# A change to a kernel

A Trainium2 kernel in raw Bass. Each change is traced through the code before it is run; then its result is given, and at the end why.

## The inputs

From the reference program:

~~~python
D_MODEL = 1024
BATCH = 1
SEQ = 256
DEPTH = 1
N_META = 16
D_SSD = D_MODEL
D_CONF = D_MODEL
D_MIX = D_SSD + D_CONF
SSD_HEADDIM = 64
SSD_HEADS = D_SSD // SSD_HEADDIM
SSD_GROUPS = 4
SSD_HPG = SSD_HEADS // SSD_GROUPS
SSD_STATE = 128
SSD_CONV = 4
SSD_CHUNK = 128
D_XBC = D_SSD + 2 * SSD_GROUPS * SSD_STATE
CONF_KERNEL = 31
D_IN = D_SSD + D_XBC + SSD_HEADS + 2 * D_CONF
PEER_HEADS = 8
PEER_NKEYS = 128
PEER_EXPERTS = PEER_NKEYS * PEER_NKEYS
PEER_DKEY = 256
PEER_TOPK = 16
PEER_BLOCK = 256
EPS = 1e-5
DEPTH_2 = 2
CHUNK = 64
Q_BLOCK = 128
N_MIXERS = 3
NEG_INF = -1e30
REL_BUCKETS = 32
REL_MAX_DIST = 128
REL_HEADS = 16
D_FF = 2816
A_HEADS = 8
A_HD = 64
A_VD = 2 * A_HD
B_HEADS = 16
B_Q_RANK = 256
B_KV_RANK = 256
B_VD = 64
IDX_HEADS = 8
IDX_DIM = 64
TOPK_MAX = 256
C_Q_HEADS = 16
C_KV_HEADS = 2
C_GROUP = C_Q_HEADS // C_KV_HEADS
C_HD = 64
WINDOW = 128
WINDOW_CHUNKS = -(-WINDOW // CHUNK)
C_BEHIND = WINDOW_CHUNKS * CHUNK
_drawn_inputs = setup_inputs
def setup_inputs(seed=0):
    out = dict(first_inputs(seed))
    for name, value in second_inputs(seed + 1).items():
        if name != "x":
            out[name + "_2"] = value
    return out
def setup_inputs(seed=0):
    import zlib
    import numpy as np
    out = dict(_drawn_inputs(seed))
    spreads = {}
    factors = {'ssd_D': 2.938, 'conf_ln_b': 2.92, 'b_q_norm_2': 8.0}
    for name, (base, spread) in spreads.items():
        noise = np.random.default_rng([zlib.crc32(name.encode()), seed]).standard_normal(out[name].shape)
        drawn = base * np.exp(spread * noise) if base else spread * noise
        out[name] = __import__('jax').numpy.asarray(drawn.astype(out[name].dtype))
    for name, factor in factors.items():
        out[name] = (out[name] * factor).astype(out[name].dtype)
    return out
~~~

## The kernel

This version passes the check below. Parts that the changes do not touch are left out, as marked.

~~~python
from contextlib import ExitStack
import numpy as np
import concourse.bass as bass
from concourse import mybir
F32 = mybir.dt.float32
F32R = mybir.dt.float32r
BF16 = mybir.dt.bfloat16
U32 = mybir.dt.uint32
ALU = mybir.AluOpType
ACT = mybir.ActivationFunctionType
AX = mybir.AxisListType.X
P = 128
D = 1024
KD = D // P
SEQ = 256
META = 16
T = META + SEQ
RING = 4
FF_CHUNKS = 2816 // P
SLOT = KD * P
# ... lines 21 to 26 left out
HEADS = 16
GROUPS = 4
PEER_HEADS = 8
TOPK = 16
KEYS = 128
# ... lines 32 to 35 left out
REL = 528
UW = T + P
BUCKETS = 32
GATED_AT = HEADS * TILE_W + 4 * T + TILE_W + 3 * REL + HEADS * P + HEADS
# ... lines 40 to 51 left out
UNIT0, OUT0, UNITS, SPLIT0 = {}, {}, {}, {}
_u = _o = _v = 0
for _name, _units, _m, _outs, _nb in PHASES:
    UNIT0[_name], OUT0[_name], UNITS[_name], SPLIT0[_name] = _u, _o, _units, _v
# ... lines 56 to 66 left out
    _c += _n
N_VEC = _c
# ... lines 69 to 75 stand in the diff
def shape_constants():
    i = np.arange(P)
    con = np.zeros((P, N_CON), np.float32)
    put = lambda name, m: con.__setitem__((slice(None), slice(CON[name], CON[name] + m.shape[1])), m)
# ... lines 80 to 82 left out
    put("mean_256", np.full((P, P), 1 / 256))
    put("mean_64", (i[:, None] // 64 == i[None, :] // 64) / 64)
    put("mean_128", np.full((P, P), 1 / P))
    put("upper", i[:, None] <= i[None, :])
# ... lines 87 to 94 stand in the diff
    mask = np.concatenate(see, axis=1).astype(np.float32)
    rel = np.arange(REL) - (T - 1)
    n = np.abs(rel)
    half, exact = BUCKETS // 2, BUCKETS // 4
    large = exact + (np.log(np.maximum(n, 1).astype(np.float32) / np.float32(exact))
                     / np.float32(np.log(128 / exact)) * np.float32(half - exact)).astype(np.int32)
    bucket = np.where(rel > 0, half, 0) + np.where(n < exact, n, np.minimum(large, half - 1))
# ... lines 102 to 108 stand in the diff
        def sb(name, shape, dt=F32):
# ... lines 110 to 126 stand in the diff
        sq = sb("sq", [P, KD, T])
        rstd = sb("rstd", [P, T])
        std = sb("std", [P, T])
        with nc.sbuf_tensor("ring_lo", [P, RING, SLOT], F32R) as ring_lo:
# ... lines 131 to 136 left out
        top_i = sb("top_i", [P, 2, TOPK], U32)
        top_a = sb("top_a", [P, 2, TOPK], U32)
        ps = ctx.enter_context(nc.psum_tensor("ps", [P, 8, 512], F32))
        ident = con[:, CON["ident"]:CON["ident"] + P]
        def C(name, n=P):
            return con[:, CON[name]:CON[name] + n]
# ... lines 143 to 149 stand in the diff
        KEY_CHUNKS = [(0, P), (P, P), (2 * P, META)]
        class Carve:
            def __init__(self, base, size):
                self.base, self.at, self.size = base, 0, size
            def __call__(self, *shape):
                n = int(np.prod(shape))
                v = self.base[:, self.at:self.at + n]
                self.at += n
                assert self.at <= self.size, (self.at, self.size)
                if len(shape) == 2:
                    v = v.rearrange("p (a b) -> p a b", b=shape[1])
                elif len(shape) == 3:
                    v = v.rearrange("p (a b c) -> p a b c", b=shape[1], c=shape[2])
                return v
        def bc(v, axis, n):
            shape = list(v.shape)
            shape.insert(axis, n)
            return v.unsqueeze(axis).broadcast_to(shape)
        def at(v, i):
            if isinstance(i, int):
                return v[:, i]
            return v[:, bass.ds(i, 1)].rearrange("p a n -> p (a n)")
        vec_loaded, con_loaded, h_loaded = sem("vec_loaded"), sem("con_loaded"), sem("h_loaded")
        slot_loaded = [sem(f"slot_loaded_{i}") for i in range(RING)]
        unit_done = sem("unit_done")
        acc_free = sem("acc_free")
# ... lines 176 to 183 left out
            def link(ins):
                count[0] += 1
                ins.then_inc(step, 1)
                eng.wait_ge(step, count[0])
# ... lines 188 to 199 left out
        slot_t = sb("slot_t", [P, 3, SEQ])
        onehot = slot_t[0:BUCKETS, :, :].rearrange("p a t -> p (a t)")[:, 0:REL]
        rel_w = slot_t[0:BUCKETS, :, :].rearrange("p a t -> p (a t)")[:, REL:REL + HEADS]
        with nc.sbuf_tensor("mixer_part", [P, P * SEQ - REL - 2 * KD * HEADS], F32):
            with nc.sbuf_tensor("w_dt_hi", [P, KD, HEADS], F32R) as w_dt_hi:
                with nc.sbuf_tensor("w_dt_lo", [P, KD, HEADS], F32R) as w_dt_lo:
                    pass
        with nc.sbuf_tensor("before", [P, GATED_AT], F32):
            with nc.sbuf_tensor("gated_hi", [P, FF_CHUNKS, T], F32R) as gated_hi:
                with nc.sbuf_tensor("gated_lo", [P, FF_CHUNKS, T], F32R) as gated_lo:
                    with nc.sbuf_tensor("o_hi", [P, KD, T], F32R) as o_hi:
                        with nc.sbuf_tensor("o_lo", [P, KD, T], F32R) as o_lo:
                            with nc.sbuf_tensor("w_heads_hi", [P, KD, 8], F32R) as w_heads_hi:
                                with nc.sbuf_tensor("w_heads_lo", [P, KD, 8], F32R) as w_heads_lo:
                                    pass
        big = sb("big", [P, P * SEQ])
        m1 = Carve(big, P * SEQ)
# ... lines 217 to 220 left out
        xbc = m1(16, T)
# ... lines 222 to 224 left out
        conf = mix[:, KD:2 * KD, :]
# ... lines 226 to 231 left out
        b_tok = m1(2, GROUPS * P)
        conv_at = m1.at
        ecs, dec_l = m1(2, 512), m1(2, 512)
        gate_at = m1.at
# ... lines 236 to 241 stand in the diff
        m1.at = gate_at
        gate_std = m1(GROUPS, SEQ)
        m1.at = conv_at
        conv = m1(4, T)
# ... lines 246 to 251 left out
        hid = big[:, :].rearrange("p (i t) -> p i t", t=SEQ)
        m2 = Carve(big, P * SEQ)
        y_tok = m2(2, D)
        m2.at = P * SEQ - HEADS * (SEQ + KEYS + 2 * KEYS)
        q_t = m2(16, SEQ)
        keys_t = m2(16, KEYS)
# ... lines 258 to 273 stand in the diff
        mask = m3(1, TILE_W)
        top = m3.at
# ... lines 276 to 283 left out
        m3.at = GATED_AT + 2 * (FF_CHUNKS + KD) * T
# ... lines 285 to 292 left out
        m3.at = GATED_AT + 2 * (FF_CHUNKS + KD) * T + 2 * KD * 8 + 3 * D
# ... lines 294 to 296 left out
        m3.at = top
# ... lines 298 to 313 left out
        m3.at = turn_at
        pb_odd = m3(2, SOFT_W)
        assert m3.at <= turn_at + T + SEQ + 16 + 4 * SEQ
        m3.at = GATED_AT + 2 * (FF_CHUNKS + KD) * T + 2 * KD * 8
# ... lines 318 to 333 left out
        mean_mm, centred, csq_done, cstd_done, ln_in, mix_ready = [
            sem(n) for n in ("mean_mm", "centred", "csq_done", "cstd_done", "ln_in", "mix_ready")]
# ... lines 336 to 348 stand in the diff
            sem(n) for n in ("rel_loaded", "u_mm", "u_copied", "u_spread", "mask_loaded", "bias_loaded", "bias_ready")]
        silu_ready, gated_ready = sem("silu_ready"), sem("gated_ready")
# ... lines 351 to 365 left out
        b_logits, b_soft_in, b_exp, b_p_ready, b_turned, b_copied, b_o_mm = [
            sem(n) for n in ("b_logits", "b_soft_in", "b_exp", "b_p_ready", "b_turned", "b_copied", "b_o_mm")]
# ... lines 368 to 375 stand in the diff
        def part_high(eng, name, it, c):
            u = UNIT0[name] + c
            eng.wait_ge(slot_loaded[u % RING], (it + (u // RING + 1)) * 16)
            nc.scalar.activation(w_hi[:, u % RING, :], ring[:, u % RING, :], ACT.Copy).then_inc(hi_done, 1)
        def part_low(eng, name, it, c):
            u, v = UNIT0[name] + c, SPLIT0[name] + c
            eng.wait_ge(hi_done, it * 4 + (v + 1))
            eng.tensor_tensor(ring_lo[:, u % RING, :], ring[:, u % RING, :], w_hi[:, u % RING, :].bitcast(F32),
                              ALU.subtract).then_inc(split_done, 1)
# ... lines 385 to 390 left out
        def _(sp):
            def load_unit(name, i, s):
                w = a[name]
# ... lines 394 to 405 stand in the diff
            sp.dma_start(con[:, :], a["con"]).then_inc(con_loaded, 16)
            sp.dma_start(w_dt.rearrange("p k c -> p (k c)"), a["w_dt"]).then_inc(wdt_loaded, 16)
            for s in range(2):
                load_unit("xbc", s, s)
            sp.dma_start(onehot, a["onehot"]).then_inc(rel_loaded, 16)
            sp.dma_start(rel_w, a["rel"]).then_inc(rel_loaded, 16)
# ... lines 412 to 439 stand in the diff
            sp.wait_ge(u_spread, 16)
            skewed = bias_rows[:, P - 1:P - 1 + P * (REL - 1)].rearrange("h (q r) -> q h r", r=REL - 1)
            sp.dma_start(bias[:, :, 0:TILE_1], skewed[:, :, P:P + TILE_1]).then_inc(bias_loaded, 16)
            sp.dma_start(bias[:, :, TILE_1:TILE_W], skewed[:, :, 0:T]).then_inc(bias_loaded, 16)
# ... lines 444 to 447 left out
            for i, (part, n) in enumerate([(p, k) for p, n in (("b_lat", 4), ("b_idx", 1), ("b_uq", 9), ("b_uv", 2))
                                           for k in range(n)]):
                u = UNIT0["b_in"] + i
                sp.wait_ge(unit_done, u - RING + 1)
# ... lines 452 to 459 left out
        def _(pe):
# ... lines 461 to 482 left out
            def normed(c0, c1=T):
                return lambda k: hw_hi[:, k, c0:c1], lambda k: hw_lo[:, k, c0:c1]
# ... lines 485 to 494 left out
            def loop_8(name, parts, n, norm=None, c0=0, first=0, last=None):
                u0, o0 = SPLIT0[name], OUT0[name]
                if not first and not norm:
                    pe.wait_ge(acc_free, o0)
                if norm:
                    for s in range(RING):
                        pe.wait_ge(acc_free, o0 + s - 3)
                        if norm == "ffn1" and s == 0:
                            ffn1_first(u0, acc_bank(s, n), *parts)
                            continue
                        split(u0 + s + 1, s, acc_bank(s, n), *parts, normed_before=8 * NORM[norm] if s == 0 else None)
                        if s == 0:
                            summed_stats(norm, c0)
                with pe.Fori(1 if norm else first, last or UNITS[name] // RING) as it:
                    for s in range(RING):
                        pe.wait_ge(acc_free, it * 4 + (o0 + s - 3))
                        split(it * 4 + (u0 + s + 1), s, acc_bank(s, n), *parts)
# ... lines 512 to 557 left out
                    nc.tensor.matmul(ps[0:n, 4, a0:a0 + HEADS], C("upper")[0:n, 0:n], r, start=True, stop=True)
                    nc.tensor.matmul(ps[0:n, 4, a0 + HEADS:a0 + 2 * HEADS], C("later")[0:n, 0:n], r, start=True, stop=True)
                    last = nc.tensor.matmul(ps[:, 4, a0 + 2 * HEADS:a0 + 3 * HEADS], C("ones")[0:n, :], r, start=True, stop=True)
# ... lines 561 to 607 left out
            def mix_step(i):
# ... lines 609 to 611 left out
                for r in range(4):
                    hd = 4 * g + r
                    p0, c0 = (r % 2) * 64, (1 + r // 2) * P
                    dst = ps[p0:p0 + 64, (7, 3)[i % 2], c0:c0 + P]
# ... lines 616 to 702 left out
            for t in range(2):
                for b in range(4):
                    i = 4 * t + b
                    pe.wait_ge(acc_free, OUT0["query"] + (16 if t else 4 * b + 4))
                    if i >= 2:
                        pe.wait_ge(s_done, i - 1)
                    for j in range(4):
                        last = nc.tensor.matmul(ps[:, 5 + i % 2, j * P:(j + 1) * P], q_t[:, 4 * b + j, t * P:(t + 1) * P],
# ... lines 711 to 737 stand in the diff
                pe.wait_ge(hid_split, it * 4 + (s + 1))
# ... lines 739 to 745 stand in the diff
                last.then_inc(unit_done, 1)
            for s in range(RING):
                up_unit(0, s, s == 0, False)
            with pe.Fori(1, UNITS["up"] // RING - 1) as it:
                for s in range(RING):
                    up_unit(it, s, False, False)
            for s in range(RING):
                up_unit(UNITS["up"] // RING - 1, s, False, s == RING - 1)
            for j in range(KD):
# ... lines 755 to 761 stand in the diff
                n = 8 * NORM["ffn1"]
# ... lines 763 to 809 left out
            def spread_qk(i):
                hd, part = i // 2, i % 2
# ... lines 812 to 814 left out
                rows = pair_rows[:, row:row + 2, :].rearrange("p a n -> p (a n)")
# ... lines 816 to 887 left out
            nc.tensor.matmul(ps[:, 2, 0:2], C("ones")[0:64, :], small[0:64, 0, 0:2], start=True, stop=True).then_inc(lam_mm, 1)
# ... lines 889 to 1106 left out
        def _(dve):
# ... lines 1108 to 1122 left out
            def low(name, c, it=0):
                part_low(V_, name, it, c)
# ... lines 1125 to 1260 left out
            def keep_state(c):
                dve.wait_ge(state_mm, c + 1)
                for half in range(2):
                    dst = state[:, c, half * 512:(half + 1) * 512]
# ... lines 1265 to 1273 left out
            def decay_in(i):
                c, g = 1 + i // 4, i % 4
                dve.wait_ge(x_mm, i + 1)
                dst = dec_l[:, i % 2, :].rearrange("p (r l) -> p r l", l=P)
# ... lines 1278 to 1283 left out
            def decay_out(i):
                dve.wait_ge(dec_done, i + 1)
                dst = dec_l[:, i % 2, :].rearrange("p (r l) -> p r l", l=P)
# ... lines 1287 to 1343 left out
            for e in range(16):
                V_.tensor_tensor(q_t[:, e, :], result("query", e, SEQ), rstd[:, META:T], ALU.mult).then_inc(acc_free, 1)
                if e:
                    low("query", e + 2)
                if e < KD:
                    V_.scalar_tensor_tensor(sq[:, e, META:T], h[:, e, META:T], V("norm_ffn", e), rstd[:, META:T],
                                            ALU.mult, ALU.mult).then_inc(xn_raw, 1)
            dve.wait_ge(xn_raw, KD)
            for k in range(KD):
                link(V_.tensor_copy(hw_hi[:, k, META:T], sq[:, k, META:T]))
                V_.tensor_tensor(hw_lo[:, k, META:T], sq[:, k, META:T], hw_hi[:, k, META:T].bitcast(F32),
                                 ALU.subtract).then_inc(xn_ready, 1)
            def top16(values, places, src):
                for r in range(2):
                    v, ix = values[:, 8 * r:8 * r + 8], places[:, 8 * r:8 * r + 8]
                    step(V_.max(v, src))
# ... lines 1360 to 1463 stand in the diff
                V_.tensor_tensor(hid_parts[:, 2 + b, :], at(hid, it * 4 + c), hid_parts[:, b, :].bitcast(F32),
                                 ALU.subtract).then_inc(hid_split, 1)
# ... lines 1466 to 1480 left out
            link(V_.tensor_tensor(hw_lo[:, :, 0:META], scaled, hw_hi[:, :, 0:META].bitcast(F32), ALU.subtract))
            link(V_.tensor_tensor(meta_sq, h_meta, h_meta, ALU.mult))
            for s in range(UNITS["up"] - RING, UNITS["up"]):
# ... lines 1484 to 1496 stand in the diff
                V_.scalar_tensor_tensor(hw_lo[:, k, META:T], h[:, k, META:T], gain_1[:, k:k + 1], hw_hi[:, k, META:T].bitcast(F32),
                                        ALU.mult, ALU.subtract).then_inc(hw_ready, 1)
# ... lines 1499 to 1566 left out
            def norm_qk(i):
                hd, part = i // 2, i % 2
# ... lines 1569 to 1776 left out
        def _(act):
# ... lines 1778 to 1786 left out
            def high(name, c, it=0):
                part_high(act, name, it, c)
# ... lines 1789 to 1841 left out
            def tap_product(n):
                for at_step in range(made[0], min(made[0] + n, len(POOL_TILES) * POOL_STEPS)):
# ... lines 1844 to 1853 left out
                    for k in range(2 * p, min(2 * p + 2, CONF_TAPS)):
                        dst = (products[:, p % 2, :] if p else tap_sums)[:, (k % 2) * SEQ:(k % 2 + 1) * SEQ]
# ... lines 1856 to 1901 left out
            for k in range(KD):
                act.wait_ge(centred, k + 1)
                A_(hid_sq(k), conf[:, k, :], ACT.Square).then_inc(csq_done, 1)
            act.wait_ge(mean_mm, 2)
            A_(std[:, 0:SEQ], ps[:, 4, 0:SEQ], ACT.Sqrt, bias=eps[EPS_1]).then_inc(cstd_done, 1)
            for k in range(KD):
                act.wait_ge(ln_in, k + 1)
                A_(mix[:, KD + k, :], conf[:, k, :], ACT.Silu, bias=V("ln_b", k), scale=V("ln_g", k)).then_inc(mix_ready, 1)
            for k in range(KD):
                act.wait_ge(acc_free, OUT0["mix_out"] + k + 1)
                A_(sq[:, k, META:T], h[:, k, META:T], ACT.Square).then_inc(sq_ready, 1)
                if 5 <= k < 7:
                    high("query", k - 5)
            high("query", 2)
            root("peer", META, EPS_1)
# ... lines 1917 to 1958 stand in the diff
                for s in range(RING):
                    high("up", s + 2, it)
                    hidden_high(it, s + 2)
            A_(table_in, eps[EPS_2], ACT.Sqrt)
            for s in range(UNITS["up"] - RING, UNITS["up"]):
                high("up", s + 2)
                if s + 2 < UNITS["up"]:
# ... lines 1966 to 1972 stand in the diff
                A_(sq[:, k, META:T], h[:, k, META:T], ACT.Square).then_inc(sq_ready, 1)
            def ffn(f, c0):
                high(f"ffn{f}_in", 2)
                if f == 1:
                    act.wait_ge(stat_ready, NORM["ffn1"] + 1)
                    A_(std[:, 0:META], ps[:, 4, 0:META], ACT.Sqrt, bias=eps[EPS_2])
                    A_(std[:, META:T], ps[:, 4, META:T], ACT.Sqrt, bias=eps_both).then_inc(std_ready, 1)
                    A_(q_a[:, 0, 0:SEQ], ps[:, 5, 0:SEQ], ACT.Sqrt, bias=eps[EPS_1]).then_inc(h_ready, 1)
# ... lines 1981 to 2023 left out
            def a_exp(hd):
                act.wait_ge(soft_in, hd + 1)
                c = 16 + 12 * (hd % 2)
                for m in range(2):
                    s = soft[:, 2 * (hd % 2) + m, :]
                    for r, (a0, a1) in enumerate(((0, TILE_1), (TILE_1, TILE_W))):
                        i = c + 2 * m + r
                        ins = A_(s[:, a0:a1], s[:, a0:a1], ACT.Exp, bias=small[:, 0, i + 4:i + 5],
                                 accum_out=small[:, 0, i + 8:i + 9])
# ... lines 2033 to 2191 left out
            for j in range(KD):
                if j < 4:
                    high("b_out", j + 4)
                elif j < 6:
                    high("ffn4_in", j - 4)
                act.wait_ge(acc_free, OUT0["b_out"] + j + 1)
                A_(sq[:, j, META:T], h[:, j, META:T], ACT.Square).then_inc(sq_ready, 1)
# ... lines 2199 to 2204 stand in the diff
            nc.gpsimd.memset(group_mean, 0.0).then_inc(pads_clear, 1)
            pool.wait_ge(pads_clear, 3)
            nc.gpsimd.tensor_copy(group_mean[:, GROUPS - 1:GROUPS], C("mean_256", 1)).then_inc(pads_clear, 1)
            for e in range(UNITS["xbc"] + 10):
                part_low(nc.gpsimd, "xbc", 0, e)
            for c in range(2):
# ... lines 2211 to 2213 left out
                nc.gpsimd.tensor_tensor(xdtd[0:n, c, :].rearrange("p (h d) -> p h d", d=64),
                                        xdt[0:n, c, :].rearrange("p (h d) -> p h d", d=64),
                                        bc(cum[0:n, c, HEADS:2 * HEADS], 2, 64), ALU.mult).then_inc(xdtd_done, 1)
# ... lines 2217 to 2235 left out
            for i in range(8):
# ... lines 2237 to 2243 left out
                nc.gpsimd.tensor_tensor(cs_c[:, i % 2, :].rearrange("p (r l) -> p r l", l=P),
                                        ecs[:, i % 2, :].rearrange("p (r l) -> p r l", l=P),
                                        bc(xbc[:, 12 + g, t0:t0 + P], 1, 4), ALU.mult).then_inc(cs_done, 1)
                tap_add(2)
            tap_add(len(POOL_TILES) * POOL_STEPS - added[0])
            def sum_squares(norm, c0):
                at0 = (KD - 1) * SUMMED[norm]
                for k in range(1, KD):
                    pool.wait_ge(sq_ready, 8 * NORM[norm] + k + 1)
                    if k > 1:
# ... lines 2254 to 2267 stand in the diff
            nc.gpsimd.memset(head_mean[:, :], 0.0).then_inc(means_made, 1)
            pool.wait_ge(means_made, 1)
# ... lines 2270 to 2276 left out
            nc.gpsimd.tensor_copy(head_mean[:, KD - 1:KD], C("mean_128", 1)).then_inc(means_made, 1)
# ... lines 2278 to 2311 left out
def layout(i):
# ... lines 2313 to 2347 left out
    a["vec"] = np.concatenate([
# ... lines 2349 to 2352 left out
        np.tile(f["a_qk_norm_2"][0], (1, 2)).T, pad(f["a_lambda_2"][0].T), f["a_subln_2"][0][:, None],
# ... lines 2354 to 2368 left out
~~~

## The check

Each version is built for the chip and then run in the instruction-level simulator with its race detector on. The run must end, and the outputs must be finite and agree with the reference within bounds. A version can fail by a data race, a semaphore race, a deadlock, NaN or inf, wrong values, a read of memory that it has not written, or a refusal by the build. The simulator fills memory that was never written with NaN and refuses most reads of bytes that still belong to an earlier tile.

## Change 1, to the kernel above

~~~diff
--- before.py
+++ after.py
@@ -69,7 +69,7 @@
 CON = {}
 _c = 0
 for _name, _n in [("ident", P), ("mean_d", P), ("ones", P), ("mean_256", P), ("mean_64", P),
-                  ("mean_128", P), ("upper", P), ("later", P), ("causal", P), ("iota", P), ("iota_8", 16), ("eps", 2)]:
+                  ("mean_128", P), ("upper", P), ("later", P), ("causal", P), ("iota", P), ("eps", 2), ("place", 2), ("token", 2)]:
     CON[_name] = _c
     _c += _n
 N_CON = _c
@@ -87,8 +87,9 @@
     put("later", i[:, None] > i[None, :])
     put("causal", np.where(i[:, None] <= i[None, :], 0, NEG))
     put("iota", np.broadcast_to(i, (P, P)))
-    put("iota_8", np.broadcast_to(8 * np.arange(16), (P, 16)))
     put("eps", np.broadcast_to([EPS_1, EPS_2], (P, 2)))
+    put("place", np.broadcast_to([KEYS * SEQ, SEQ], (P, 2)))
+    put("token", np.stack([i, P + i], 1))
     chunk = np.concatenate([np.zeros(META), 1 + np.arange(SEQ) // 64])
     see = [np.where(chunk[None, :w] <= chunk[META + P * t:META + P * (t + 1), None], 0, NEG)
            for t, w in ((0, TILE_1), (1, T))]
@@ -102,7 +103,9 @@
     onehot = (np.arange(BUCKETS)[:, None] == bucket[None, :]).astype(np.float32)
     return con, mask, onehot
 def build(nc, a, out):
-    h_spill = nc.dram_tensor("h_spill", (P, KD, SEQ), F32, kind="Internal").ap()
+    gates = nc.dram_tensor("gates", (KEYS * KEYS * SEQ, 1), F32, kind="Internal").ap()
+    gate_pairs = gates.rearrange("(n e p t) o -> n p e (t o)", e=2, p=P, t=SEQ)
+    gate_units = gates.rearrange("(e p t) o -> e p (t o)", p=P, t=SEQ)
     bias_rows = nc.dram_tensor("bias_rows", (HEADS, P * REL), F32, kind="Internal").ap()
     u_table = nc.dram_tensor("u_table", (HEADS, REL), F32, kind="Internal").ap()
     with ExitStack() as ctx:
@@ -110,17 +113,10 @@
             return ctx.enter_context(nc.sbuf_tensor(name, shape, dt))
         def sem(name):
             return ctx.enter_context(nc.semaphore(name))
-        with nc.sbuf_tensor("router", [P, KD * T], F32) as router:
-            pass
-        with nc.sbuf_tensor("hot_keys_2", [P, 2, 8, P], F32) as hot_b:
-            pass
         h = sb("h", [P, KD, T])
-        with nc.sbuf_tensor("high_digit", [P, P, 16], F32) as high_digit:
-            with nc.sbuf_tensor("diff", [P, 2, 8, P], F32) as diff:
-                pass
         hw_hi = sb("hw_hi", [P, KD, T], F32R)
         hw_lo = sb("hw_lo", [P, KD, T], F32R)
-        with nc.sbuf_tensor("hots", [P, KD * T], F32) as hots:
+        with nc.sbuf_tensor("router", [P, KD * T], F32) as router:
             pass
         with nc.sbuf_tensor("hid_parts", [P, 4, SEQ], F32R) as hid_parts:
             pass
@@ -143,7 +139,7 @@
         def V(name, j=0, rows=P):
             return vec[0:rows, VEC[name] + j:VEC[name] + j + 1]
         eps = {EPS_1: con[:, CON["eps"]:CON["eps"] + 1], EPS_2: con[:, CON["eps"] + 1:CON["eps"] + 2]}
-        TURN_AT = 28
+        EXP_AT = [7 + 25 * g // 4 for g in range(2 * PEER_HEADS)]
         LOW_ROUNDS = (0, 1, 2, 4, 5)
         SOFT_W = 2 * P + 3 * P
         SOFT_TILES = ((0, TILE_1), (2 * P, 2 * P + T))
@@ -236,6 +232,7 @@
         cs_c = m1(2, 512)
         products = m1(2, 512)
         group_mean = m1(1, GROUPS - 1 + P)[:, 0, :]
+        blank = m1(1, SEQ)[:, 0, :]
         m1_end = m1.at
         m1.at = state_at
         state = m1(2, D)
@@ -258,16 +255,15 @@
         SAFE = m2.at // SEQ // RING
         scores = m2(2, HEADS, KEYS)
         rt = Carve(router, KD * T)
+        gate = rt(2, P)
+        slot = rt(2, P).bitcast(U32)
         top_v, top_f = rt(2, TOPK), rt(2, TOPK)
+        pos_f, place, top_0, gate_sum = rt(2, TOPK), rt(1, TOPK)[:, 0, :], rt(1, HEADS)[:, 0, :], rt(1, HEADS)[:, 0, :]
+        rt.at = RING * SEQ
+        gate_tile = rt(RING, SEQ)
+        rt.at = RING * SEQ
         cand = rt(TOPK, TOPK)
-        pick_a, pick_b = rt(TOPK, TOPK), rt(TOPK, TOPK)
-        pos_f = rt(2, TOPK)
-        exp_1, exp_2, gate = rt(2, P), rt(2, P), rt(2, P)
-        gsum = rt(2, PEER_HEADS)
-        ht = Carve(hots, KD * T)
-        hot_a = ht(2, 8, P)
-        zeros = ht(1, P)[:, 0, :]
-        exp_high, exp_low = rt(2, P), rt(2, P)
+        pick = rt(TOPK, 2, TOPK)
         m3 = Carve(big, P * SEQ)
         bias = m3(HEADS, TILE_W)
         up_a, up_b = m3(2, T), m3(2, T)
@@ -336,13 +332,13 @@
         conf_done, tap_products, tap_added = sem("conf_done"), sem("tap_products"), sem("tap_added")
         keys_loaded, s_mm, s_done, xn_ready = [
             sem(n) for n in ("keys_loaded", "s_mm", "s_done", "xn_ready")]
-        gate_in, gate_exp, route_turned = [
-            sem(n) for n in ("gate_in", "gate_exp", "route_turned")]
+        gate_in, gate_exp, gate_ready = [
+            sem(n) for n in ("gate_in", "gate_exp", "gate_ready")]
+        blank_made, blanked = sem("blank_made"), sem("blanked")
+        scattered = [sem(f"scattered_{t}") for t in range(2)]
+        gate_loaded = [sem(f"gate_loaded_{s}") for s in range(RING)]
         y_tok_ready, y_tok_half = sem("y_tok_ready"), sem("y_tok_half")
-        gates_mm, gated_hid, y_acc = sem("gates_mm"), sem("gated_hid"), sem("y_acc")
-        slots_ready = sem("slots_ready")
-        hot_dve, hot_act, hot_diff, hot_abs = [
-            sem(n) for n in ("hot_dve", "hot_act", "hot_diff", "hot_abs")]
+        gated_hid, y_acc = sem("gated_hid"), sem("y_acc")
         meta_loaded = sem("meta_loaded")
         u_saved = sem("u_saved")
         rel_loaded, u_mm, u_copied, u_spread, mask_loaded, bias_loaded, bias_ready = [
@@ -368,8 +364,8 @@
         part_mm, score_step = sem("part_mm"), sem("score_step")
         hi_done = sem("hi_done")
         split_done = sem("split_done")
-        hid_hi_done, hid_split, h_spilled, h_back, xn_raw, gated_raw, gated_hi_done, hwf_ready = [
-            sem(n) for n in ("hid_hi_done", "hid_split", "h_spilled", "h_back", "xn_raw", "gated_raw", "gated_hi_done", "hwf_ready")]
+        hid_hi_done, hid_split, xn_raw, gated_raw, gated_hi_done, hwf_ready = [
+            sem(n) for n in ("hid_hi_done", "hid_split", "xn_raw", "gated_raw", "gated_hi_done", "hwf_ready")]
         def hid_sq(k):
             return glu[:, k, 0:SEQ]
         block = ctx.enter_context(nc.Block())
@@ -394,12 +390,20 @@
                 m, c = w.shape[2], w.shape[3]
                 src = w[i] if isinstance(i, int) else w[bass.ds(i, 1)].rearrange("a p k c -> (a p) k c")
                 sp.dma_start(ring[:, s, 0:m * c], src.rearrange("p k c -> p (k c)")).then_inc(slot_loaded[s], 16)
-            def stream(name, first=0, last=None):
+            def clear_pair(n):
+                dst = gate_pairs[n] if isinstance(n, int) else gate_pairs[bass.ds(n, 1)].rearrange("a p e t -> (a p) e t")
+                sp.dma_start(dst, bc(blank, 1, 2)).then_inc(blanked, 16)
+            def stream(name, first=0, last=None, pair0=None):
                 u0, n = UNIT0[name], UNITS[name]
                 with sp.Fori(first, last or n // RING) as it:
                     for s in range(RING):
                         sp.wait_ge(unit_done, it * RING + (u0 + s - RING + 1))
                         load_unit(name, it * RING + s, s)
+                        if pair0 is not None:
+                            clear_pair(it * RING + (pair0 + s))
+            def load_gate(i, s):
+                src = gate_units[i] if isinstance(i, int) else gate_units[bass.ds(i, 1)].rearrange("a p t -> (a p) t")
+                sp.dma_start(gate_tile[:, s, :], src).then_inc(gate_loaded[s], 16)
             sp.dma_start(h[:, :, META:T], a["x"]).then_inc(h_loaded, 16)
             sp.dma_start(h[:, :, 0:META], a["meta"]).then_inc(h_loaded, 16)
             sp.dma_start(vec[:, :], a["vec"]).then_inc(vec_loaded, 16)
@@ -412,28 +416,34 @@
             for s in range(2, RING):
                 load_unit("xbc", s, s)
             sp.dma_start(w_heads[:, :, :].rearrange("p k c -> p (k c)"), a["w_heads"]).then_inc(rel_loaded, 16)
-            stream("xbc", 1)
-            for name in ("conf", "z"):
-                stream(name)
+            sp.wait_ge(blank_made, 1)
+            stream("xbc", 1, None, -RING)
+            stream("conf", 0, None, 12)
+            stream("z", 0, None, 28)
             for i in range(UNITS["mix_out"]):
                 half, j = i // KD, i % KD
                 u = UNIT0["mix_out"] + i
                 sp.wait_ge(unit_done, u - RING + 1)
                 load_unit("mix_out", 2 * j + half, u % RING)
-            stream("query", 0, 2)
+                clear_pair(36 + i)
+            stream("query", 0, 2, 52)
             sp.wait_ge(hw_ready, 8 * NORM["peer"] + 8)
             sp.dma_start(keys_t.rearrange("p k c -> p (k c)"), a["keys"]).then_inc(keys_loaded, 16)
-            stream("query", 2, 3)
-            sp.wait_ge(acc_free, OUT0["mix_out"] + KD)
-            sp.dma_start(h_spill, h[:, :, META:T]).then_inc(h_spilled, 16)
+            stream("query", 2, 3, 52)
             stream("query", 3)
             stream("down")
+            for t in range(2):
+                sp.wait_ge(scattered[t], 16 * PEER_HEADS * TOPK)
+            for s in range(RING):
+                load_gate(s, s)
             stream("up", 0, 1)
-            sp.wait_ge(gates_mm, SEQ // 8)
-            sp.wait_ge(h_spilled, 16)
-            sp.dma_start(h[:, :, META:T], h_spill).then_inc(h_back, 16)
             sp.dma_start(h[:, :, 0:META], a["meta_2"]).then_inc(meta_loaded, 16)
-            stream("up", 1)
+            with sp.Fori(1, UNITS["up"] // RING) as it:
+                for s in range(RING):
+                    sp.wait_ge(unit_done, it * RING + (UNIT0["up"] + s - RING + 1))
+                    load_unit("up", it * RING + s, s)
+                    sp.wait_ge(gated_hid, it * RING + (s - RING + 1))
+                    load_gate(it * RING + s, s)
             stream("ffn1_in", 0, 1)
             sp.wait_ge(y_acc, KD)
             sp.dma_start(mask[:, 0, :], a["mask"]).then_inc(mask_loaded, 16)
@@ -711,27 +721,7 @@
                                                 keys_t[:, 4 * b + j, :], start=True, stop=True)
                     last.then_inc(s_mm, 1)
             pe.wait_ge(xn_ready, KD)
-            loop_8("down", normed(META), SEQ, last=TURN_AT)
-            pe.wait_ge(gate_in, 2)
-            for i, v in enumerate((exp_1, exp_high, gate, exp_low)):
-                for t in range(2):
-                    dst = ps[:, 4 + (2 * i + t) // 4, ((2 * i + t) % 4) * P:((2 * i + t) % 4 + 1) * P]
-                    last = nc.tensor.transpose(dst, v[:, t, :], ident)
-            last.then_inc(route_turned, 1)
-            loop_8("down", normed(META), SEQ, first=TURN_AT)
-            pe.wait_ge(acc_free, OUT0["up"])
-            for n in range(SEQ // 8):
-                b = n % 2
-                pe.wait_ge(hot_dve, n + 1)
-                pe.wait_ge(hot_act, n + 1)
-                if n >= 2:
-                    pe.wait_ge(gated_hid, n - 1)
-                for i in range(8):
-                    last = nc.tensor.matmul(ps[:, 2 * b + i // 4, (i % 4) * P:(i % 4 + 1) * P], hot_b[:, b, i, :],
-                                            hot_a[:, b, i, :], start=True, stop=True)
-                last.then_inc(gates_mm, 1)
-            pe.wait_ge(acc_free, OUT0["ffn1_in"])
-            pe.wait_ge(gated_hid, SEQ // 8)
+            loop_8("down", normed(META), SEQ)
             def up_unit(it, s, start, stop):
                 b = s % PARTS
                 pe.wait_ge(split_done, it * 4 + (SPLIT0["up"] + s + 1))
@@ -739,7 +729,7 @@
                 for t in range(2):
                     for part, weight in ((b, w_hi), (b, ring_lo), (2 + b, w_hi)):
                         for half in range(2):
-                            last = nc.tensor.matmul(ps[:, 2 * t + half, :], hid_parts[:, part, t * P:(t + 1) * P],
+                            last = nc.tensor.matmul(ps[:, 4 + 2 * t + half, :], hid_parts[:, part, t * P:(t + 1) * P],
                                                     weight[:, s, half * 512:(half + 1) * 512],
                                                     start=start and (part, weight) == (b, w_hi),
                                                     stop=stop and part == 2 + b)
@@ -755,7 +745,7 @@
                 pe.wait_ge(y_tok_ready, j // 4 + 1)
                 pe.wait_ge(y_tok_half, j // 4 + 1)
                 for t in range(2):
-                    last = nc.tensor.transpose(ps[:, 4 + j // 2, (j % 2) * SEQ + t * P:(j % 2) * SEQ + (t + 1) * P],
+                    last = nc.tensor.transpose(ps[:, j // 2, (j % 2) * SEQ + t * P:(j % 2) * SEQ + (t + 1) * P],
                                                y_tok[:, t, j * P:(j + 1) * P], ident)
                 last.then_inc(y_acc, 1)
             def ffn1_first(u0, bank_out, hi, lo):
@@ -1360,104 +1350,50 @@
                     step(V_.max_index(ix, v, src))
                     if r == 0:
                         step(V_.match_replace(src, v, src, TAKEN))
-            def lookup(dst, place, table, pick):
-                step(V_.tensor_tensor(pick, bc(place, 2, TOPK), bc(C("iota", TOPK), 1, TOPK), ALU.is_equal))
-                step(V_.tensor_tensor(pick, pick, bc(table, 1, TOPK), ALU.mult))
-                step(V_.tensor_reduce(dst, pick, AX, ALU.add))
             results, ahead = [0], [2]
             def step(ins):
                 link(ins)
                 results[0] += 1
-                if results[0] % 4 == 0 and ahead[0] < RING * SAFE + 2:
+                if results[0] % 4 == 0 and ahead[0] < RING * SAFE:
                     low("down", ahead[0])
                     ahead[0] += 1
+            def finish_gate(g):
+                hd, t = g // 2, g % 2
+                span = slice(hd * TOPK, (hd + 1) * TOPK)
+                dve.wait_ge(gate_exp, g + 1)
+                step(V_.reciprocal(gate_sum[:, g:g + 1], gate_sum[:, g:g + 1]))
+                V_.tensor_scalar(gate[:, t, span], gate[:, t, span], gate_sum[:, g:g + 1], None, ALU.mult).then_inc(gate_ready, 1)
             dve.wait_ge(xn_ready, KD)
-            dve.wait_ge(h_spilled, 16)
-            link(V_.memset(zeros, 0.0))
-            for t in range(2):
-                dve.wait_ge(s_done, 4 * t + 4)
-                for hd in range(PEER_HEADS):
-                    for half in range(2):
-                        top16(top_v[:, half, :], top_i[:, half, :], scores[:, t, 2 * hd + half, :])
-                    step(V_.tensor_copy(top_f[:, :, :], top_i[:, :, :]))
-                    step(V_.tensor_tensor(cand, bc(top_v[:, 0, :], 2, TOPK), bc(top_v[:, 1, :], 1, TOPK), ALU.add))
-                    span = slice(hd * TOPK, (hd + 1) * TOPK)
-                    top16(gate[:, t, span], top_a[:, 0, :], cand.rearrange("p a b -> p (a b)"))
-                    step(V_.tensor_scalar(top_a[:, 1, :], top_a[:, 0, :], 15, None, ALU.bitwise_and))
-                    step(V_.tensor_scalar(top_a[:, 0, :], top_a[:, 0, :], 4, None, ALU.logical_shift_right))
-                    step(V_.tensor_copy(pos_f[:, :, :], top_a[:, :, :]))
-                    lookup(exp_1[:, t, span], pos_f[:, 0, :], top_f[:, 0, :], pick_a)
-                    lookup(exp_2[:, t, span], pos_f[:, 1, :], top_f[:, 1, :], pick_b)
-            g3 = gate.rearrange("p t (h k) -> p (t h) k", k=TOPK)
-            less = cand.rearrange("p a b -> p (a b)")
-            g_in = less.rearrange("p (g k) -> p g k", k=TOPK)
-            link(V_.tensor_tensor(g_in, g3, g3[:, :, 0:1].broadcast_to([P, TOPK, TOPK]), ALU.subtract))
-            V_.tensor_copy(g3, g_in).then_inc(gate_in, 1)
-            low_u = less.bitcast(U32).rearrange("p (t s) -> p t s", s=P)
-            dve.wait_ge(gate_in, 1)
-            link(V_.tensor_copy(low_u, exp_2))
-            link(V_.tensor_scalar(low_u, low_u, 7, None, ALU.bitwise_and))
-            link(V_.tensor_copy(exp_low, low_u))
-            link(V_.tensor_tensor(exp_high, exp_2, exp_low, ALU.subtract))
-            assert ahead[0] <= RING * TURN_AT - 2
-            while ahead[0] < RING * TURN_AT - 2:
+            for g in range(2 * PEER_HEADS):
+                hd, t = g // 2, g % 2
+                span = slice(hd * TOPK, (hd + 1) * TOPK)
+                if g < 2:
+                    dve.wait_ge(s_done, 4 * t + 4)
+                for half in range(2):
+                    top16(top_v[:, half, :], top_i[:, half, :], scores[:, t, 2 * hd + half, :])
+                step(V_.tensor_tensor(top_f, top_i[:, :, :], bc(C("place", 2), 2, TOPK), ALU.mult))
+                step(V_.tensor_tensor(cand, bc(top_v[:, 0, :], 2, TOPK), bc(top_v[:, 1, :], 1, TOPK), ALU.add))
+                top16(gate[:, t, span], top_a[:, 0, :], cand.rearrange("p a b -> p (a b)"))
+                step(V_.tensor_scalar(top_0[:, g:g + 1], gate[:, t, hd * TOPK:hd * TOPK + 1], -1.0, None, ALU.mult))
+                V_.tensor_scalar(top_a[:, 1, :], top_a[:, 0, :], 15, None, ALU.bitwise_and).then_inc(gate_in, 1)
+                dve.wait_ge(gate_in, g + 1)
+                step(V_.tensor_scalar(top_a[:, 0, :], top_a[:, 0, :], 4, None, ALU.logical_shift_right))
+                step(V_.tensor_copy(pos_f, top_a[:, :, :]))
+                step(V_.tensor_tensor(pick, bc(pos_f.rearrange("p h k -> p k h"), 3, TOPK),
+                                      bc(bc(C("iota", TOPK), 1, 2), 1, TOPK), ALU.is_equal))
+                step(V_.tensor_tensor(pick, pick, bc(top_f, 1, TOPK), ALU.mult))
+                step(V_.tensor_reduce(place, pick.rearrange("p k h j -> p k (h j)"), AX, ALU.add))
+                step(V_.tensor_scalar(slot[:, t, span], place, C("token", 2)[:, t:t + 1], None, ALU.add))
+                if g:
+                    finish_gate(g - 1)
+            assert ahead[0] <= RING * SAFE
+            for s in range(RING):
                 low("down", ahead[0])
                 ahead[0] += 1
-            dve.wait_ge(gate_exp, 1)
-            sums = gsum.rearrange("p t h -> p (t h)")
-            link(V_.tensor_reduce(sums, g3, AX, ALU.add))
-            link(V_.reciprocal(sums, sums))
-            V_.tensor_tensor(g3, g3, bc(sums, 2, TOPK), ALU.mult).then_inc(gate_in, 1)
-            for s in range(4):
-                low("down", RING * TURN_AT - 2 + s)
-            dve.wait_ge(route_turned, 1)
-            flat = slot_t.rearrange("p a t -> p (a t)")
-            low_keys = std[:, 0:SEQ]
-            V_.tensor_copy(flat[:, 0:512], ps[:, 4, :])
-            V_.tensor_copy(flat[:, 512:768], ps[:, 5, 0:256])
-            V_.tensor_copy(low_keys, ps[:, 5, 256:512]).then_inc(slots_ready, 1)
-            dve.wait_ge(slots_ready, 1)
-            gate_low = ps[:, 4:8, :].rearrange("p b (t k) -> p (b t) k", k=8)
-            def low_digits(q):
-                toks = slice(64 * q, 64 * q + 64)
-                v = gate_low[:, toks, :]
-                link(V_.tensor_tensor(v, bc(low_keys[:, toks], 2, 8), bc(C("iota", 8), 1, 64), ALU.is_equal))
-                link(V_.tensor_tensor(v, v, bc(slot_t[:, 2, toks], 2, 8), ALU.mult))
-            for q in range(4):
-                low("down", RING * TURN_AT + 2 + q)
-                low_digits(q)
-            with dve.Fori(TURN_AT + 1, UNITS["down"] // RING) as it:
-                for s in range(RING):
-                    low("down", s + 2, it)
-            def high_digits(q):
-                at_tok = 64 * (q % 2)
-                link(V_.tensor_tensor(high_digit[:, at_tok:at_tok + 64, :], bc(slot_t[:, 1, 64 * q:64 * q + 64], 2, 16),
-                                      bc(C("iota_8", 16), 1, 64), ALU.is_equal))
-            def one_hots(n):
-                if n >= 2:
-                    dve.wait_ge(gates_mm, n - 1)
-                at_tok = 8 * (n % 16)
-                V_.tensor_tensor(hot_b[:, n % 2, :, :].rearrange("p t (a k) -> p t a k", k=8),
-                                 bc(high_digit[:, at_tok:at_tok + 8, :], 3, 8), bc(gate_low[:, 8 * n:8 * n + 8, :], 2, 16),
-                                 ALU.mult).then_inc(hot_dve, 1)
-            def gate_hidden(n):
-                dve.wait_ge(gates_mm, n + 1)
-                v = hid[:, :, 8 * n:8 * n + 8]
-                b = n % 2
-                V_.tensor_tensor(v, v, ps[:, 2 * b:2 * b + 2, :].rearrange("p c (t i) -> p i (c t)", i=P),
-                                 ALU.mult).then_inc(gated_hid, 1)
-            dve.wait_ge(unit_done, UNIT0["up"])
-            high_digits(0)
-            one_hots(0)
-            one_hots(1)
-            high_digits(1)
-            for n in range(SEQ // 8):
-                gate_hidden(n)
-                if n in (8, 16):
-                    dve.wait_ge(hot_dve, n)
-                    high_digits(n // 8 + 1)
-                if n + 2 < SEQ // 8:
-                    one_hots(n + 2)
+            finish_gate(2 * PEER_HEADS - 1)
+            while ahead[0] < UNITS["down"] + 2:
+                low("down", ahead[0])
+                ahead[0] += 1
             def hidden_low(it, c):
                 dve.wait_ge(hid_hi_done, it * 4 + (c + 1))
                 b = c % PARTS
@@ -1484,13 +1420,12 @@
                 low("up", s + 2)
                 if s + 2 < UNITS["up"]:
                     hidden_low(0, s + 2)
-            dve.wait_ge(h_back, 16)
             dve.wait_ge(unit_done, UNIT0["up"] + UNITS["up"])
             for half in range(2):
-                V_.tensor_copy(y_tok[:, 1, half * 512:(half + 1) * 512], ps[:, 2 + half, :]).then_inc(y_tok_ready, 1)
+                V_.tensor_copy(y_tok[:, 1, half * 512:(half + 1) * 512], ps[:, 6 + half, :]).then_inc(y_tok_ready, 1)
             def add_y(j):
                 dve.wait_ge(y_acc, j // 2 * 2 + 2)
-                V_.tensor_tensor(h[:, j, META:T], ps[:, 4 + j // 2, (j % 2) * SEQ:(j % 2 + 1) * SEQ], h[:, j, META:T],
+                V_.tensor_tensor(h[:, j, META:T], ps[:, j // 2, (j % 2) * SEQ:(j % 2 + 1) * SEQ], h[:, j, META:T],
                                  ALU.add).then_inc(h_ready, 1)
             def first_lo(k):
                 dve.wait_ge(hw_high, KD + k + 1)
@@ -1917,42 +1852,32 @@
             for e in range(1, 16):
                 high("query", e + 2)
             act.wait_ge(u_saved, 16)
+            act.wait_ge(blanked, 16 * KEYS // 2)
             for i in range(8):
                 t, b = i // 4, i % 4
                 act.wait_ge(s_mm, i + 1)
                 A_(scores[:, t, 4 * b:4 * b + 4, :].rearrange("p j k -> p (j k)"), ps[:, 5 + i % 2, :], ACT.Copy).then_inc(s_done, 1)
-            def hots_act(n):
-                b = n % 2
-                rows = hot_a[:, b, :, :].rearrange("p i k -> p (i k)")
-                act.wait_ge(hot_diff, n + 1)
-                if n >= 2:
-                    act.wait_ge(gates_mm, n - 1)
-                A_(rows, diff[:, b, :, :].rearrange("p i k -> p (i k)") if n >= 2 else rows, ACT.Abs).then_inc(hot_abs, 1)
-                act.wait_ge(hot_abs, n + 1)
-                A_(rows, rows, ACT.Relu, bias=C("ones", 1), scale=-1.0).then_inc(hot_act, 1)
+            act.dma_start(bias_rows.rearrange("h (q r) -> h q r", r=REL), bc(u_table, 1, P)).then_inc(u_spread, 16)
             def hidden(first, last):
-                with act.Fori(first, last) as it:
-                    for s in range(RING):
-                        high("down", s + 2, it)
-                        act.wait_ge(unit_done, it * RING + (UNIT0["down"] + s + 1))
-                        A_(at(hid, it * RING + s), ps[:, s, 0:SEQ], ACT.Gelu).then_inc(acc_free, 1)
+                for i in range(first, last):
+                    high("down", i + 2)
+                    act.wait_ge(unit_done, UNIT0["down"] + i + 1)
+                    A_(hid[:, i, :], ps[:, i % RING, 0:SEQ], ACT.Gelu).then_inc(acc_free, 1)
             act.wait_ge(s_mm, 8)
-            hidden(0, TURN_AT - 1)
-            act.wait_ge(gate_in, 1)
-            g = gate.rearrange("p t k -> p (t k)")
-            A_(g, g, ACT.Exp).then_inc(gate_exp, 1)
-            hidden(TURN_AT - 1, P // RING - 1)
-            hots_act(0)
-            hots_act(1)
-            hidden(P // RING - 1, P // RING)
+            at_unit = 0
+            for g in range(2 * PEER_HEADS):
+                hd, t = g // 2, g % 2
+                hidden(at_unit, EXP_AT[g])
+                at_unit = EXP_AT[g]
+                act.wait_ge(gate_in, g + 1)
+                v = gate[:, t, hd * TOPK:(hd + 1) * TOPK]
+                A_(v, v, ACT.Exp, bias=top_0[:, g:g + 1], accum_out=gate_sum[:, g:g + 1]).then_inc(gate_exp, 1)
+            hidden(at_unit, UNITS["down"])
             def hidden_high(it, c):
                 if not (isinstance(it, int) and it * 4 + c < PARTS):
                     act.wait_ge(unit_done, it * 4 + (UNIT0["up"] + c - 1))
+                act.wait_ge(gated_hid, it * 4 + (c + 1))
                 A_(hid_parts[:, c % PARTS, :], at(hid, it * 4 + c), ACT.Copy).then_inc(hid_hi_done, 1)
-            act.dma_start(bias_rows.rearrange("h (q r) -> h q r", r=REL), bc(u_table, 1, P)).then_inc(u_spread, 16)
-            for n in range(2, SEQ // 8):
-                hots_act(n)
-            act.wait_ge(gated_hid, SEQ // 8)
             hidden_high(0, 0)
             hidden_high(0, 1)
             with act.Fori(0, UNITS["up"] // RING - 1) as it:
@@ -1966,7 +1891,7 @@
                     hidden_high(0, s + 2)
             act.wait_ge(unit_done, UNIT0["up"] + UNITS["up"])
             for half in range(2):
-                A_(y_tok[:, 0, half * 512:(half + 1) * 512], ps[:, half, :], ACT.Copy).then_inc(y_tok_half, 1)
+                A_(y_tok[:, 0, half * 512:(half + 1) * 512], ps[:, 4 + half, :], ACT.Copy).then_inc(y_tok_half, 1)
             for k in range(KD):
                 act.wait_ge(h_ready, k + 1)
                 A_(hw_hi[:, k, META:T], h[:, k, META:T], ACT.Copy, scale=gain_1[:, k:k + 1]).then_inc(hw_high, 1)
@@ -2199,6 +2124,7 @@
             ffn(4, META)
         @block.gpsimd
         def _(pool):
+            nc.gpsimd.memset(blank, 0.0).then_inc(blank_made, 1)
             nc.gpsimd.memset(glu[:, :, 0:CONF_TAPS - 1], 0.0).then_inc(pads_clear, 1)
             pool.wait_ge(con_loaded, 16)
             nc.gpsimd.tensor_copy(ident_bf[:, :], ident).then_inc(pads_clear, 1)
@@ -2254,14 +2180,25 @@
                         pool.wait_ge(sq_sum, at0 + k - 1)
                     nc.gpsimd.tensor_tensor(sq[:, 0, c0:T], sq[:, 0, c0:T], sq[:, k, c0:T], ALU.add).then_inc(sq_sum, 1)
             sum_squares("peer", META)
-            pool.wait_ge(slots_ready, 1)
-            for n in range(SEQ // 8):
-                if n == 2:
-                    pool.wait_ge(unit_done, UNIT0["up"])
-                if n >= 4:
-                    pool.wait_ge(hot_abs, n - 1)
-                nc.gpsimd.tensor_tensor((diff if n >= 2 else hot_a)[:, n % 2, :, :], bc(C("iota"), 1, 8),
-                                        bc(slot_t[:, 0, 8 * n:8 * n + 8], 2, P), ALU.subtract).then_inc(hot_diff, 1)
+            pool.wait_ge(blanked, 16 * KEYS // 2)
+            for g in range(2 * PEER_HEADS):
+                hd, t = g // 2, g % 2
+                pool.wait_ge(gate_ready, g + 1)
+                if hd:
+                    pool.wait_ge(scattered[t], 16 * TOPK * hd)
+                for k in range(hd * TOPK, (hd + 1) * TOPK):
+                    nc.gpsimd.indirect_dma_start(gates, bass.IndirectOffsetOnAxis(slot[:, t, k:k + 1], 0), gate[:, t, k:k + 1], None,
+                                                 compute_op=ALU.add).then_inc(scattered[t], 16)
+            def gate_hidden(it, s):
+                i = it * RING + s
+                pool.wait_ge(gate_loaded[s], it * 16 + 16)
+                nc.gpsimd.tensor_tensor(at(hid, i), at(hid, i), gate_tile[:, s, :], ALU.mult).then_inc(gated_hid, 1)
+            for s in range(RING):
+                gate_hidden(0, s)
+            pool.wait_ge(acc_free, OUT0["up"])
+            with pool.Fori(1, UNITS["up"] // RING) as it:
+                for s in range(RING):
+                    gate_hidden(it, s)
             pool.wait_ge(sq_ready, 8 * NORM["ffn1"] + KD)
             nc.gpsimd.memset(pair_mean[:, :], 0.0)
             nc.gpsimd.memset(q_mean[:, :], 0.0)
~~~

### Trace

1. Hunks in order.
- Constants: `iota_8` goes; `place` and `token`, two columns each, come.
- DRAM: `h_spill` goes; `gates`, 128·128·256 fp32, comes with views `gate_pairs` and `gate_units`.
- SBUF: `router` moves from the bytes of `h` to those of `sq`, beside `hid_parts`; `hot_b`, `high_digit`, `diff` and `hots` go.
- `EXP_AT`; `blank` in the m1 carve; a new `rt` carve.
- Semaphores: `gate_ready`, `blank_made`, `blanked`, `scattered[2]`, `gate_loaded[4]` come; the hot, gates and spill ones go.
- SP: `clear_pair`, `load_gate`, a new up loop.
- PE: the route transposes and one-hot matmuls go; up accumulates in banks 4-7, y is transposed into banks 0-3.
- DVE: one routing loop of 16 groups. ACT: unrolled `hidden`, an exp per group. Pool: 256 accumulating scatters, then the gating multiply.

2. Clears. `stream("xbc", 1, None, -RING)`: with 16 units (`xbc = m1(16, T)`), it=1..3 gives n = 0..11. conf starts at 12, z at 28, `clear_pair(36 + i)` covers 36..51, and query covers 52..59 then, at it=2, 8+52+s = 60..63. The stated starts fit 16, 8 and 16 units: 64 pairs. Each pair is 2·128·256 elements, so 64 pairs fill 4,194,304 elements. `blanked` ends at 64·16 = 1024, and `16 * KEYS // 2` is 1024. Every waiter asks for the full sum, so partial increments of DMAs in flight cannot satisfy it early. `sp.wait_ge(blank_made, 1)` precedes the first clear.

3. Can `blank` be overwritten while clears still read it? The m2 carve reuses `big`: q_t begins at 32768 − 16·640 = 22528, keys_t at 26624, scores at 28672. ACT's scores and hid writes follow `act.wait_ge(blanked, 16 * KEYS // 2)`. DVE's q_t writes and the keys DMA have no such wait. If `blank` sat in 22528..28672 this would be a race. Its address depends on left-out m1 lines, so it stays open.

4. `rt` carve, in floats: gate 256, slot 256, top_v 32, top_f 32, pos_f 32, then 16+16+16 = 656, under RING·SEQ = 1024. gate_tile ends at 2048; cand 256 + pick 512 from 1024 end at 1792. The size is 2176. `hid_parts` is 1024 floats, so it covers gate and slot but not gate_tile. Who orders these? gate_tile loads follow both `scattered` waits, which follow `gate_ready` 16, after DVE's last use of cand and pick. hid_parts is written after `act.wait_ge(gated_hid, ...)`, later still. The earlier sq contents were read by DVE itself before `xn_ready`, which it waits for at KD. ACT's next sq writes follow `h_ready`, after all up units. The overlay closes.

5. Routing arithmetic. `top_f` = key·32768 or key·256; the largest slot is 127·32768 + 127·256 + 255 = 4194303, below 2^24, thus exact in the fp32 ALU that the Trainium skill describes for VectorE. `pick` is [P,16,2,16]; all operands expand to that shape, three free dimensions, as the removed one-hot product used. Position p splits into p>>4 for half 0 and p&15 for half 1, matching cand's [a,b]. The AND reads `top_a[:, 0, :]` before the shift overwrites it, with `dve.wait_ge(gate_in, g + 1)` between. Slot = exp_1·32768 + exp_2·256 + token; `gate_units` takes unit exp_1, partition exp_2, free token. The old matmul had hot_b (exp_2) on partitions and hot_a (exp_1) as columns, so the orientation agrees.

6. Softmax: `top_0` is linked before the `gate_in` increment, ACT exps with that bias into `gate_sum`, `finish_gate` waits `gate_exp`, inverts with a link, then multiplies. No read precedes its writer.

7. Deadlock between DVE and ACT? Each group has 15 top16 steps and 9 others, 24, plus a reciprocal. Before `finish_gate(g)` inside the loop there are 25g+48 steps, so ahead = 14 + 25g//4; ACT's exp g needs units below 7 + 25g//4. For g=0: 14 against 7. In reverse, before `gate_in` g+1 there are 25g+17 steps (18 for g=0), so the highest low is at most 6 + 25g//4, while ACT has issued highs to 8 + 25g//4. For g=7: 192 steps, low 49; ACT at EXP_AT 50 has issued high 51. At the end, 399 steps leave ahead = 101; the four lows reach 104, whose high is at `hidden` unit 102, after exp 15, which needs only units below 100. No cycle. Lows 128 and 129 are up units 0 and 1, loaded by SP only after `scattered`; `finish_gate(15)` precedes them, so that closes too.

8. Scores against hid: SAFE = 28672/256/4 = 28, so units from 112 overwrite scores. ACT passes unit 100 only after `gate_in` 16, the last score read being earlier on DVE. Closed.

9. Scatter. Accumulate must be issued from GpSimd, and it is. The skill warns that repeated indices in one DMA, or another accumulate in flight on the same bytes, lose additions. In one DMA partitions are distinct tokens. The 16 DMAs of a head name distinct (a,b) pairs, hence distinct experts. Another head may repeat an expert: `pool.wait_ge(scattered[t], 16 * TOPK * hd)` waits for all earlier ones of that t; for hd=1 256, for hd=7 1792. The two t differ in token. The final 16·8·16 = 2048 matches SP's wait. Actual addresses in flight are therefore disjoint.

10. Gating. `gate_loaded[s]` has one load in flight: SP reloads after `gated_hid` ≥ it·4+s−3. First trip: `gate_hidden(0, s)` reads hid 0..3, completed by ACT before exp 15 and so before `gate_ready` 16. Later trips follow `acc_free, OUT0["up"]`. Middle, it=16, s=1: reload waits `gated_hid` 62, the multiply of unit 61. Last: unit 127 waits `gate_loaded[3]` 512; ACT waits `gated_hid` 128. Matches.

11. PSUM. Up in 4-7 follows the score copies, ACT's gelu and the hidden splits. The y copies read 4,5 on ACT and 6,7 on DVE after the last unit. y transposes go to 0-3, whose gelu reads finished long before. Does ffn1's first accumulation, probably in bank 0, meet `add_y(1)` reading bank 0? `add_y(0)` and `add_y(1)` both wait `y_acc` 2; where PE starts the new group depends on the left-out `ffn1_first` waits and the DVE interleaving. If the first `hw_ready` comes after `add_y(1)`, it is safe. Open.

12. Removed spill: `h` is no longer overlaid, so `h_back` is unneeded. The meta load goes after `scattered`; the layer-one readers are far behind. `u_spread` moves earlier, still after `u_saved`.

13. Weighing. Counts, capacities, indices and cross-engine progress all close. The riskiest new access is the accumulating scatter, closed by `pool.wait_ge(scattered[t], 16 * TOPK * hd)` and the token in the index. What remains is the place of `blank` and the reuse of bank 0, both decided in unseen lines; neither shows a fault in the printed ones. If it failed, a data race is the likeliest form. The forecast is a pass.

Verdict before the run: it passes the check (chance of passing: 66 in 100).

### Result

The version passed the check. It also gave the right result on a Trainium2 chip.

## Why change 1 passed

A near version deadlocked:

~~~text
DeadlockException: Deadlock detected!
simulate(): machine quiescent with 55 timeline(s) still parked — deadlock:
  core 0 I-10019: parked on SemWait { wait: SyncWait { sync_type: semaphore, id: 170, ant_name: Some("gate_exp"), wait_mode: sem_ge_imm, wait_value: Some(15), wait_reg: None }, receive_overhead_ns: 7 }
  core 0 I-12920: parked on SemWait { wait: SyncWait { sync_type: semaphore, id: 107, ant_name: Some("unit_done"), wait_mode: sem_ge_imm, wait_value: Some(174), wait_reg: None }, receive_overhead_ns: 8 }
[cut]
~~~

From that version to this one:

~~~diff
--- before.py
+++ after.py
@@ -140,5 +140,5 @@
             return vec[0:rows, VEC[name] + j:VEC[name] + j + 1]
         eps = {EPS_1: con[:, CON["eps"]:CON["eps"] + 1], EPS_2: con[:, CON["eps"] + 1:CON["eps"] + 2]}
-        EXP_AT = [min(7 + 13 * g // 2 + 4, UNITS["down"] - 4) for g in range(2 * PEER_HEADS)]
+        EXP_AT = [7 + 25 * g // 4 for g in range(2 * PEER_HEADS)]
         LOW_ROUNDS = (0, 1, 2, 4, 5)
         SOFT_W = 2 * P + 3 * P
@@ -1387,6 +1387,9 @@
                 if g:
                     finish_gate(g - 1)
+            assert ahead[0] <= RING * SAFE
+            for s in range(RING):
+                low("down", ahead[0])
+                ahead[0] += 1
             finish_gate(2 * PEER_HEADS - 1)
-            assert ahead[0] <= RING * SAFE
             while ahead[0] < UNITS["down"] + 2:
                 low("down", ahead[0])
~~~

The place that could most easily have broken is the cross-wait between the routing loop on DVE and `hidden` on ACT. DVE's `finish_gate(g)` waits `gate_exp` g+1. Before issuing exp g, ACT waits for every down unit below `EXP_AT[g]`. PE can complete a unit only after DVE has issued its `low`, and inside the routing loop `low` comes out once per four steps. The rule comes from the code: `EXP_AT[g]` must not exceed `ahead[0]` when DVE reaches `finish_gate(g)`.

A group has 24 steps, plus one reciprocal per finished gate, so at that point, for g up to 14, `ahead[0]` is 14 + 25g//4. `EXP_AT = [7 + 25 * g // 4 ...]` stays seven units below it for those g. `finish_gate(15)` stands after the loop: there the second hunk's four lows raise `ahead[0]` from 101 to 105 against an `EXP_AT` of 100, so with the new table the rule would hold at g=15 without them too.

The near version's 11 + 13g//2 grows faster. At g=12 it is 89 against 89 and at g=13 95 against 95; at g=14 it is 102 against 101. Its lows then reach only unit 100, while exp 14 needs unit 101.

The message fits: I-10019 waits `gate_exp` 15, which is `finish_gate(14)`. I-12920 waits `unit_done` 174, likely ACT at unit 101, since 16+16+8+16+16 = 72 units come first and 72+101+1 = 174.

The trace in hindsight. The forecast was right. Step 7 decided it: it counted 25g+48 steps before `finish_gate(g)`, obtained 14 + 25g//4 against 7 + 25g//4, and checked the reverse direction through `gate_in`. That is the relation the near version breaks at g=14. Steps 3 and 11 ended open on left-out lines: the address of `blank`, and PE's reuse of bank 0 beside `add_y(1)`. The passing run with the race detector on reports no race at either; the unseen lines that decide them are not shown. The unit counts in step 2 agree with the message's 174.

To carry over. When one engine's schedule table is paced by work that another engine issues between its own steps, count those steps and compare both growth rates up to the last index: a table that fits at g=13 can deadlock at g=14.
